# A change to a kernel

A Trainium2 kernel in raw Bass. Each change is traced through the code before it is run; then its result is given, and at the end why.

## The inputs

From the reference program:

~~~python
D_MODEL = 1024
BATCH = 1
SEQ = 512
DEPTH = 1
CHUNK = 64
HEAD_DIM = 64
N_HEADS_SB = 4
N_HEADS_CH = 8
CONV_CH = 256
CONV_WIDTH = 3
N_PREV_CHUNKS = 8
BAND = (N_PREV_CHUNKS + 1) * CHUNK
REL_CLIP = 128
Q_BLOCK = 128
D_SB = N_HEADS_SB * HEAD_DIM
D_CH = N_HEADS_CH * HEAD_DIM
D_MIX = D_SB + D_CH + CONV_CH
D_IN = 3 * D_SB + 3 * D_CH + 3 * CONV_CH
N_OUT_GROUPS = D_MIX // HEAD_DIM
D_FF = ((8 * D_MODEL // 3 + 255) // 256) * 256
EPS = 1e-6
CONV_CH_2 = D_MODEL
CONV_WIDTH_2 = 31
N_Q_HEADS = 16
N_KV_HEADS = 2
GROUP = N_Q_HEADS // N_KV_HEADS
ATTN_W = N_Q_HEADS * HEAD_DIM
KV_W = N_KV_HEADS * HEAD_DIM
WINDOW = 128
BLOCK = 128
ROPE_THETA = 10000.0
PEER_HEADS = 8
N_KEYS = 128
N_EXPERTS = N_KEYS * N_KEYS
PEER_DKEY = 256
PEER_DHALF = PEER_DKEY // 2
PEER_TOPK = 16
PEER_CHUNK = 128
IN_COLS = 2 * CONV_CH_2 + ATTN_W + 2 * KV_W + 2 * D_MODEL
NEG = -1e30
_drawn_inputs = setup_inputs
def setup_inputs(seed=0):
    out = dict(first_inputs(seed))
    for name, value in second_inputs(seed + 1).items():
        if name != "x":
            out[name + "_2"] = value
    return out
def setup_inputs(seed=0):
    import zlib
    import numpy as np
    out = dict(_drawn_inputs(seed))
    spreads = {}
    factors = {'q_norm_w': 4.404,
     'k_norm_w': 5.506,
     'out_norm_w': 3.567,
     'ffn_norm_w': 4.873,
     'norm1_g_2': 8.0,
     'b_in_2': 8.0,
     'conv_b_2': 64.0,
     'conv_ln_g_2': 64.0,
     'conv_ln_b_2': 64.0,
     'attn_sinks_2': 200.0,
     'norm2_g_2': 64.0,
     'final_g_2': 23.037}
    for name, (base, spread) in spreads.items():
        noise = np.random.default_rng([zlib.crc32(name.encode()), seed]).standard_normal(out[name].shape)
        drawn = base * np.exp(spread * noise) if base else spread * noise
        out[name] = __import__('jax').numpy.asarray(drawn.astype(out[name].dtype))
    for name, factor in factors.items():
        out[name] = (out[name] * factor).astype(out[name].dtype)
    return out
~~~

## The kernel

This version passes the check below. Parts that the changes do not touch are left out, as marked.

~~~python
from contextlib import ExitStack
import concourse.bass as bass
import numpy as np
from concourse import mybir
F32 = mybir.dt.float32
F32R = mybir.dt.float32r
F16 = mybir.dt.float16
I32 = mybir.dt.int32
U32 = mybir.dt.uint32
ALU = mybir.AluOpType
ACT = mybir.ActivationFunctionType
AX_X = mybir.AxisListType.X
P = 128
S = 512
D = 1024
KD = D // P
NT = S // P
EPS = 1e-6
HD = 64
# ... lines 20 to 29 left out
TAPS = 31
SWA_PAIRS = 8
PAIRS_PER_KV = 4
STEPS = 2 * NT
PH = 8
# ... lines 35 to 44 stand in the diff
_at = 0
for _n, _c in SLOTS:
    FIRST[_n] = _at
    _at += _c
N_SLOTS = _at
COUNT = dict(SLOTS)
U0, V0 = N_SLOTS, N_SLOTS + US
ALL_SLOTS = N_SLOTS + 2 * US
assert N_SLOTS % 2 == 0 and US % 2 == 0
# ... lines 54 to 60 stand in the diff
    VAT[_n] = _at
    _at += _c
NVEC = _at
SPLITS = ["n0", "gn", "n1", "n2", "ln", "at", "mg", "n3"]
def rolled(eng, n, unroll, body):
    full = n // unroll
    if full > 1:
        with eng.Fori(0, full) as i:
            for r in range(unroll):
                body(i * unroll + r, r)
    elif full == 1:
        for r in range(unroll):
            body(r, r)
    for r in range(n - full * unroll):
        body(full * unroll + r, r)
def build(nc, ins, out):
    with ExitStack() as ctx:
        def sb(name, shape, dt=F32):
            return ctx.enter_context(nc.sbuf_tensor(name, shape, dt))
        sems = {}
        def sem(name):
            if name not in sems:
                sems[name] = ctx.enter_context(nc.semaphore(name))
            return sems[name]
        cst = sb("cst", [P, len(CST), P])
        vec = sb("vec", [P, NVEC])
        ident, mean, iota, blk64, negtri, negone, rot = (cst[:, i, :] for i in range(len(CST)))
        def v(name, i=0, n=1):
            return vec[:, VAT[name] + i:VAT[name] + i + n]
        def vd(name, i, n=1):
            return vec[:, VAT[name]:VAT[name] + dict(VECS)[name]][:, bass.ds(i, n)]
        ps = ctx.enter_context(nc.psum_tensor("ps", [P, 8, S], F32))
        hh = sb("hh", [P, KD, S], F32R)
        hl = sb("hl", [P, KD, S], F32R)
        xT = sb("xT", [P, KD, S])
# ... lines 96 to 102 stand in the diff
        tmp = esb("tmp", [P, 2, S])
        sqb = esb("sqb", [P, 2, S])
        lnb = esb("lnb", [P, 2, S])
        one = ExitStack()
        z1 = esb("z1", [P, Z1_TILES, S], stack=one)
        yT = esb("yT", [P, KD, S], stack=one)
# ... lines 109 to 125 left out
        ffn = ExitStack()
# ... lines 127 to 130 left out
        two = ExitStack()
# ... lines 132 to 138 left out
        pos_in.close()
        kdup = esb("kdup", [P, 2, S], stack=two)
        rq = sqb
        rt = z2[:, GATE + 6:GATE + 8, :]
        ssc, spr, spt = (z2[:, GATE + 2 * i:GATE + 2 * i + 2, :].rearrange("p r (e n) -> p r e n", e=2)
# ... lines 144 to 154 stand in the diff
        topf = esb("topf", [P, 8, TOPK], stack=rout)
        best = esb("best", [P, 4, TOPK], stack=rout)
# ... lines 157 to 179 stand in the diff
            return w[:, b, :].rearrange("p (j n) -> p j n", j=2)[:, j, c * P:c * P + P]
        def vn(t):
            return vn_pairs[:, t // 2, (t % 2) * P:(t % 2) * P + P]
# ... lines 183 to 187 left out
        def tile_done(eng, name, s, half):
            if half:
                eng.wait_ge(sem("w_used"), s + (FIRST[name] + 3))
            else:
                eng.wait_ge(sem("mm_" + name), s + 1)
        def pass_by(eng, signal, count):
            eng.wait_ge(sem(signal), count)
            eng.sem_inc(sem("waits_past"), 1)
# ... lines 196 to 205 left out
        def bank_of(name, n):
            return (2 * FIRST[name] + n) % 4
        @block.sync
        def _(sp):
            for a in range(2):
                sp.dma_start(xT[:, 4 * a:4 * a + 4, :], ins["x"][:, 4 * a:4 * a + 4, :]).then_inc(sem(f"x_in{a}"), 16)
            def load(g, b):
# ... lines 213 to 229 stand in the diff
            def load_ahead(s, b):
                sp.wait_ge(sem("uv_lo"), s + 1)
                sp.dma_start(raw[:, b, :], ins["w_slots"][bass.ds(s + U0, 1), :, :].rearrange("g p n -> p (g n)")
                             ).then_inc(sem(f"w_raw{b}"), 16)
            def spill(s, b):
                sp.wait_ge(sem("a_ev"), s * 2 + 6)
                sp.dma_start(a_dram[bass.ds(s, 1), :, :].rearrange("s p n -> p (s n)"),
                             ast[:, 2 * b:2 * b + 2, :].rearrange("p j c -> p (j c)")).then_inc(sem(f"a_out{b}"), 16)
# ... lines 238 to 244 stand in the diff
                spill(s, b)
            load_ahead(2, 0)
            rolled(sp, US - 2, 2, loads_and_spills)
            loads_and_spills(US - 2, 0)
# ... lines 249 to 256 stand in the diff
                load_ahead(s + (US + 2), b)
                sp.wait_ge(sem("ga_lo"), s + 1)
                load_lists(s + 2, b)
            rolled(sp, US - 2, 2, load_values)
            for k in range(KD):
                sp.wait_ge(sem("y_t"), k + 1)
                sp.dma_start(out[:, k, :], pf[:, k, :]).then_inc(sem("out_done"), 16)
            sp.wait_ge(sem("out_done"), 16 * KD)
        @block.gpsimd
# ... lines 266 to 272 stand in the diff
                                   ).then_inc(sem("w_lo"), 1)
            def lows(a, b):
                rolled(pool, b - a, 2, lambda s, r: low(s + a, (a + r) % 2))
# ... lines 276 to 283 left out
            pool.dma_start(bt[:, :, :], ins["rel_tiles"].rearrange("h p m -> p h m")).then_inc(sem("bt_loaded"), 16)
# ... lines 285 to 302 left out
            with pool.Fori(0, FF_TILES // 2) as i:
                for q in range(2):
                    low(i * 2 + (FIRST["ffn"] + 2 + q), q)
                for q in range(2):
                    pool.wait_ge(sem("hid_h"), i * 2 + (q + 1))
                    pool.tensor_tensor(zt(hidl, i * 2 + q), hid[:, q, :], zt(hidh, i * 2 + q).bitcast(F32),
                                       ALU.subtract).then_inc(sem("hid_l"), 1)
# ... lines 310 to 322 left out
            def rotary(j, kv):
# ... lines 324 to 327 left out
                pool.tensor_tensor(rt[:, kv, :], rt[:, kv, :], csin[:, 1, :], ALU.mult).then_inc(sem("rq_a"), 1)
# ... lines 329 to 331 left out
                pool.tensor_tensor(rq[:, kv, :], rq[:, kv, :], rt[:, kv, :], ALU.add).then_inc(sem("rq"), 1)
            for kv in range(2):
                rotary(0, kv)
            def low_out(j, kv):
                pool.wait_ge(sem("sp_h"), j * 2 + (split_base("at") + kv + 1))
                k = j + kv * PAIRS_PER_KV
                pool.tensor_tensor(zt(hl, k), zt(z2, k), zt(hh, k).bitcast(F32), ALU.subtract).then_inc(sem("sp_l"), 1)
# ... lines 339 to 343 left out
                low_out(PAIRS_PER_KV - 1, kv)
            lows(FIRST["ao"] + 2, FIRST["out2"] + 2)
            split_low("mg")
# ... lines 347 to 365 stand in the diff
            act.dma_start(vec[:, :], ins["vec"]).then_inc(sem("c_loaded"), 16)
            def high(g, b):
                act.wait_ge(sem(f"w_raw{b}"), g * 8 + (16 - 8 * b))
                act.wait_ge(sem("w_used"), g + 1)
                act.activation(wh[:, b, :], raw[:, b, :], ACT.Copy).then_inc(sem("w_hi"), 1)
# ... lines 371 to 376 left out
            def highs(name):
                g0 = FIRST[name]
                rolled(act, COUNT[name], 2, lambda s, r: high(s + (g0 + 2), (g0 + r) % 2))
            def split_high(name):
                base = split_base(name)
                for k in range(KD):
                    act.wait_ge(sem("sp_t"), base + k + 1)
                    act.activation(hh[:, k, :], tmp[:, k % 2, :], ACT.Copy).then_inc(sem("sp_h"), 1)
            def rstd(ms, scratch, dst, done, count):
                act.activation(scratch, ms, ACT.Ln, bias=v("eps")).then_inc(sem(done + "_ln"), 1)
                act.wait_ge(sem(done + "_ln"), count)
                act.activation(dst, scratch, ACT.Exp, scale=-0.5).then_inc(sem(done + "_rs"), 1)
            def x_squares(n, k, x, ready, first, sq):
                act.wait_ge(sem(ready), first + k + 1)
# ... lines 391 to 397 left out
            def evacuate(name, first, last, tile, ahead=True):
                g0 = FIRST[name]
# ... lines 400 to 417 left out
            def z1_tile(n, bank):
                act.activation(zt(z1, n), ps[:, bank, :], ACT.Copy).then_inc(sem("ev_in1"), 1)
            evacuate("in1", 0, Z1_TILES, z1_tile)
            with act.Fori(0, SB_PAIRS) as p:
# ... lines 422 to 424 left out
                for e in range(2):
                    if e:
                        act.wait_ge(sem("sb_pv"), p * 2 + 1)
                    for q, b in enumerate(reversed(range(NT))):
# ... lines 429 to 433 left out
                        act.activation(ab[:, b, 0:w], ab[:, b, 0:w], ACT.Exp, scale=-1.0).then_inc(sem("sb_e"), 1)
                        act.wait_ge(sem("sb_e"), n)
                        act.activation(ab[:, b, 0:w], ab[:, b, 0:w], ACT.Ln, bias=v("one")).then_inc(sem("sb_l"), 1)
                    for q, b in enumerate(reversed(range(NT))):
# ... lines 438 to 440 left out
                        act.activation(ab[:, b, 0:w], ps[:, b, 0:w], ACT.Exp).then_inc(sem("sb_w0"), 1)
# ... lines 442 to 474 left out
            def step(p, r, last):
                if not last and r == 1:
                    squares(p + 1)
                if not last and r == 3:
                    rstds(p + 1)
                if not last or r + 1 < STEPS:
                    weights(*ahead(p, r, 1))
                turned_weights(p, r)
                if r == 1:
                    turned_values(p, 1)
                if r == NT + 1:
                    head_out(p, 0)
                    if not last:
                        turned_values(p + 1, 0)
                if r == STEPS - 1:
                    head_out(p, 1)
# ... lines 491 to 518 left out
            g0 = FIRST["ffn"]
# ... lines 520 to 559 left out
            for j in range(KD):
# ... lines 561 to 565 left out
                act.activation(hh[:, j, :], tmp[:, j % 2, :], ACT.Copy).then_inc(sem("sp_h"), 1)
# ... lines 567 to 571 left out
            def weights(j, r):
# ... lines 573 to 578 left out
                act.activation(st[:, 8:10], st[:, 4:6], ACT.Exp).then_inc(sem("sw_e"), 1)
# ... lines 580 to 586 left out
            def heads_out(j, kv):
                act.wait_ge(sem("sw_o"), j * STEPS + (kv * NT + NT + 2))
                act.activation(zt(z2, j + kv * PAIRS_PER_KV), ps[:, 4 + kv, :], ACT.Copy).then_inc(sem("sw_y"), 1)
# ... lines 590 to 592 left out
            def halves_out(j, kv):
# ... lines 594 to 596 left out
                act.activation(rt[:, kv, :], ps[:, 6 + kv, :], ACT.Copy).then_inc(sem("rh"), 1)
            def step(j, r, last):
                if not last and r % NT == 1:
                    halves_out(j + 1, r // NT)
                if not last or r + 1 < STEPS:
                    weights(*ahead(j, r, 1))
                turned_weights(j, r)
                if r == NT:
                    heads_out(j, 0)
                if r == STEPS - 1:
                    heads_out(j, 1)
# ... lines 608 to 610 left out
            act.wait_ge(sem("w_used"), FIRST["ao"] + 2)
# ... lines 612 to 618 left out
            def q_tile(n, bank):
                act.activation(zt(qT, n), ps[:, bank, :], ACT.Copy).then_inc(sem("ev_pq"), 1)
            evacuate("pq", 0, HC, q_tile)
            for n in range(NT * 4):
                act.wait_ge(sem("sc_mm"), n + 1)
                act.activation(sc[:, n // 4, 4 * (n % 4):4 * (n % 4) + 4, :],
                               ps[:, n % 2, :].rearrange("p (a n) -> p a n", a=4), ACT.Copy
                               ).then_inc(sem("sc_copied"), 1)
            def dots_out(s, b):
                act.wait_ge(sem(f"a_out{b}"), s * 8 + (16 - 8 * b))
                for j in range(2):
                    if j:
                        act.wait_ge(sem("w_used"), s + (U0 + 3))
                    else:
# ... lines 633 to 652 stand in the diff
                high(s + V0, b)
                value_weights(s, b)
            value_weights(0, 0)
            value_weights(1, 1)
            rolled(act, US - 2, 2, lambda s, b: values(s + 2, b))
# ... lines 658 to 660 left out
        def _(pe):
# ... lines 662 to 674 left out
            def slot_tiles(g, b, first_done, bank_free):
                pe.wait_ge(sem("w_lo"), g + 3)
                for half in range(2):
# ... lines 678 to 681 left out
                    last.then_inc(sem("w_used" if half else first_done), 1)
            def first_slot(g, b, split, first_done, bank_free, order=range(KD)):
# ... lines 684 to 686 left out
                for n, k in enumerate(order):
                    pe.wait_ge(sem("sp_l"), split_base(split) + n + 1 + 2)
                    for half in range(2):
                        last = three(ps[:, 2 * b + half, :], piece(wh, b, k, half), piece(wl, b, k, half),
                                     hh[:, k, :], hl[:, k, :], n == 0, n == KD - 1)
                        if n == KD - 1:
                            last.then_inc(sem("w_used" if half else first_done), 1)
            def gemm(name, split, freed=None, base=0, order=range(KD), then=None):
                g0 = FIRST[name]
                def bank_free(s, half):
                    pe.wait_ge(sem(freed or "ev_" + name), s * 2 + (half + 1 + base))
# ... lines 698 to 764 left out
            def values(p, r):
# ... lines 766 to 775 left out
            def step(p, r, last):
                if not last and r == 2:
                    mean_squares(p + 1)
                if not last and r == 3:
                    turn_values(p + 1)
                if not last or r + 3 < STEPS:
                    scores(*ahead(p, r, 3))
                values(p, r)
                if not last or r + 1 < STEPS:
                    turn(*ahead(p, r, 1))
# ... lines 786 to 805 left out
            g0 = FIRST["ffn"]
# ... lines 807 to 811 left out
            g0 = FIRST["down"]
# ... lines 813 to 866 left out
            def values(j, r):
# ... lines 868 to 877 left out
            def step(j, r, last):
                if not last and r % NT == 1:
                    halves(j + 1, r // NT)
                if not last or r + 3 < STEPS:
                    scores(*ahead(j, r, 3), 0)
                values(j, r)
                if not last or r + 3 < STEPS:
                    scores(*ahead(j, r, 3), 1)
                if not last or r + 1 < STEPS:
                    turn(*ahead(j, r, 1))
# ... lines 888 to 899 left out
            for n in range(NT * 4):
                t, c = n // 4, n % 4
                if n >= 2:
                    pe.wait_ge(sem("sc_copied"), n - 1)
                for a in range(4):
# ... lines 905 to 911 stand in the diff
                    for k in range(KD):
                        at_k = slice(j * D + k * P, j * D + k * P + P)
# ... lines 914 to 919 stand in the diff
                for j in range(2):
                    for c in range(KD):
                        at_c = slice(j * D + c * P, j * D + c * P + P)
                        last = three(ps[:, c, :], wh[:, b, at_c], wl[:, b, at_c], gah[:, b, j, :], gal[:, b, j, :],
                                     start and j == 0, stop and j == 1)
# ... lines 925 to 931 stand in the diff
            gather(US - 1, 1, stop=True)
            norm(4, fsq, bank=0)
        @block.vector
        def _(dve):
# ... lines 936 to 945 left out
            def chain(ins):
                nonlocal chained
                chained += 1
                ins.then_inc(sem("step"), 1)
                dve.wait_ge(sem("step"), chained)
# ... lines 951 to 967 left out
            for c in range(CV_TILES):
# ... lines 969 to 974 left out
                dve.tensor_tensor(y, y, z1[:, GB + c, :], ALU.mult).then_inc(sem("cv_y"), 1)
            with dve.Fori(0, SB_PAIRS) as p:
                dve.wait_ge(sem("sb_y"), p + 1)
                dve.tensor_copy(kst, zt(z1, p + KA)).then_inc(sem("sb_staged"), 1)
                dve.tensor_scalar(qst, zt(z1, p + QA), SCALE, None, ALU.mult).then_inc(sem("sb_staged"), 1)
                dve.tensor_copy(vts[:, :], zt(z1, p + VA)).then_inc(sem("sb_staged"), 1)
                for e in range(2):
                    for q, b in enumerate(reversed(range(NT))):
                        dve.wait_ge(sem("sb_l"), p * 8 + (4 * e + q + 1))
                        dve.scalar_tensor_tensor(spl[:, b, 0:S - b * P], ps[:, b, 0:S - b * P], 0.0,
                                                 ab[:, b, 0:S - b * P], ALU.max, ALU.add).then_inc(sem("sb_sp0"), 1)
            dve.wait_ge(sem("sb_y"), SB_PAIRS + 1)
            dve.wait_ge(sem("bt_ready"), 1)
            def normed(p, e):
# ... lines 989 to 991 left out
                for w, (src, dst, gain) in enumerate(((QB, cqst, "qn"), (KB, ckst, "kn"))):
                    dve.wait_ge(sem("ch_rs"), p * 2 + (w + 1))
                    dve.scalar_tensor_tensor(dst[h, :], zt(z1, p + src)[h, :], v(gain)[h, :], lnb[h, w, :], ALU.mult,
                                             ALU.mult).then_inc(sem("ch_qk"), 1)
# ... lines 996 to 1012 left out
            def step(p, r, last):
                if not last or r + 2 < STEPS:
                    shifted(*ahead(p, r, 2))
                if not last or r + 1 < STEPS:
                    divided(*ahead(p, r, 1))
                if not last and r in (NT - 1, NT + 2):
                    normed(p + 1, (r - NT + 1) // 3)
# ... lines 1020 to 1058 left out
            chain(dve.tensor_scalar(angle, angle, v("inv"), None, ALU.mult))
# ... lines 1060 to 1070 left out
            with dve.Fori(0, KD // 2) as i:
                dve.wait_ge(sem("ev_in2"), i * 2 + (GATE + 2 + 4))
                steps = TAPS + 1
# ... lines 1074 to 1088 left out
                for q in range(2):
                    dve.wait_ge(sem(f"cv2_{q}"), i * steps + steps)
# ... lines 1091 to 1109 left out
            chain(dve.tensor_scalar(nsink[:, :], v("sinks", 0, 2 * SWA_PAIRS), -1.0, None, ALU.mult))
# ... lines 1111 to 1116 left out
            def shifted(j, r):
# ... lines 1118 to 1130 left out
                dve.tensor_tensor(st[:, 4:6], st[:, 2:4], sink, ALU.subtract).then_inc(sem("sw_d"), 1)
            def divided(j, r):
# ... lines 1133 to 1135 left out
                dve.tensor_tensor(st[:, 10:12], st[:, 6:8], st[:, 8:10], ALU.add).then_inc(sem("sw_r"), 1)
                dve.wait_ge(sem("sw_r"), n * 2 + 1)
                dve.reciprocal(st[:, 12:14], st[:, 10:12]).then_inc(sem("sw_r"), 1)
# ... lines 1139 to 1141 left out
            def step(j, r, last):
                if not last or r + 2 < STEPS:
                    shifted(*ahead(j, r, 2))
                if not last or r + 1 < STEPS:
                    divided(*ahead(j, r, 1))
# ... lines 1147 to 1154 left out
            dve.wait_ge(sem("w_used"), FIRST["out2"] + 2)
            for n in range(KD):
                dve.wait_ge(sem("ev_ao"), 4 + n + 1)
                dve.wait_ge(sem("sp_l"), split_base("mg") + n + 1)
                dve.tensor_tensor(tmp[:, n % 2, :], z2[:, GATTN + n, :], z2[:, GCONV + n, :], ALU.add
                                  ).then_inc(sem("sp_t"), 1)
            add_to_x("out2")
            norm(3, "norm2", "n3")
            cand = cand_t[:, :].rearrange("p (h c) -> p h c", h=4)
            cand4 = cand_t[:, :].rearrange("p (h i j) -> p h i j", h=4, i=TOPK)
# ... lines 1165 to 1265 stand in the diff
                dve.wait_ge(sem("ga_hi"), s + 1)
                dve.tensor_tensor(gal[:, b, :, :], at[:, b, :, :], gah[:, b, :, :].bitcast(F32), ALU.subtract
                                  ).then_inc(sem("ga_lo"), 1)
            rolled(dve, US, 2, value_lows)
            for c in range(KD):
# ... lines 1271 to 1274 left out
                dve.tensor_tensor(xT[:, c, :], xT[:, c, :], ps[:, c, :], ALU.add).then_inc(sem("y_sum"), 1)
# ... lines 1276 to 1279 left out
def constants():
    i = np.arange(P)
    same64 = (i[:, None] // HD == i[None, :] // HD).astype(np.float32)
    half = HD // 2
# ... lines 1284 to 1298 left out
    return np.ascontiguousarray(np.stack([tables[n] for n in CST], axis=1).astype(np.float32))
def kernel(**inputs):
# ... lines 1301 to 1305 left out
    half = HD // 2
    inv = 10000.0 ** (-(np.arange(half, dtype=np.float32) * np.float32(2.0) / np.float32(HD)))
    packed = {
        "attn_norm": cols(a["attn_norm_w"][0]), "ffn_norm": cols(a["ffn_norm_w"][0]), "norm1": cols(a["norm1_g_2"][0]),
        "norm2": cols(a["norm2_g_2"][0]), "final": cols(a["final_g_2"]), "out_norm": cols(a["out_norm_w"][0]),
        "qn": np.tile(a["q_norm_w"][0], 2)[:, None], "kn": np.tile(a["k_norm_w"][0], 2)[:, None],
        "conv": a["conv_w"][0].reshape(3, CV_TILES, P).transpose(2, 1, 0).reshape(P, -1),
        "b_in": cols(a["b_in_2"][0]),
        "conv2": a["conv_w_2"][0].reshape(TAPS, KD, P).transpose(2, 1, 0).reshape(P, -1),
        "conv2_b": cols(a["conv_b_2"][0]), "ln_g": cols(a["conv_ln_g_2"][0]), "ln_b": cols(a["conv_ln_b_2"][0]),
# ... lines 1316 to 1322 stand in the diff
    far = np.clip(S - P + np.arange(P)[:, None] - np.arange(S)[None, :], -P, P) + P
    def by_cols(w):
        return w.reshape(KD, P, -1, 256).transpose(2, 1, 0, 3).reshape(-1, P, 2048)
    gate_up = np.stack([by_cols(a["w_gate"][0]), by_cols(a["w_up"][0])], axis=1).reshape(-1, P, 2048)
    down = a["w_down"][0].reshape(-1, 2, P, D).transpose(0, 2, 1, 3).reshape(-1, P, 2048)
# ... lines 1328 to 1330 left out
    assert [x.shape[0] for x in slots] == [c for _, c in SLOTS]
# ... lines 1332 to 1335 left out
    arrays = {
        "x": a["x"][0].reshape(S, KD, P).transpose(2, 1, 0), "cst": constants(), "vec": vec,
        "rel_tiles": a["rel_bias"][0][:, far], "positions": np.tile(a["positions_2"], (P, 1)),
# ... lines 1339 to 1343 left out
    ins = {n[3:]: nc.dram_tensor(n, x.shape, mybir.dt.from_np(x.dtype), kind="ExternalInput").ap()
# ... lines 1345 to 1349 left out
~~~

## The check

Each version is built for the chip and then run in the instruction-level simulator with its race detector on. The run must end, and the outputs must be finite and agree with the reference within bounds. A version can fail by a data race, a semaphore race, a deadlock, NaN or inf, wrong values, a read of memory that it has not written, or a refusal by the build. The simulator fills memory that was never written with NaN and refuses most reads of bytes that still belong to an earlier tile. The race detector takes semaphore waits and drains, with what follows from them, as order. Queue order serves between TensorE's matmuls and transposes, except in the row-tile case below; on another engine it does not order a compute instruction's write after an earlier compute instruction's read, whatever the distance. It also counts as data races, when nothing orders them, two engines on one PSUM bank and 32-partition quadrant, reads included; two matmuls from different row tiles of one tiling mode into one bank and quadrant; and two Pool instructions in which different Q7 cores both read or both write the same 16 partitions, the cores being counted from each operand's start partition. A wait on an engine's compute instruction covers its earlier compute instructions. Most reads of SBUF or PSUM bytes last written under another tensor's name are refused, padding included.

## Change 1, to the kernel above

~~~diff
--- before.py
+++ after.py
@@ -35,10 +35,16 @@
 HC = 2 * PH
 NKEYS = 128
 TOPK = 16
-UNITS = 2 * NT
 US = NKEYS // 2
-UNIT_LOADS = 4
-CLEARS = 32
+TB = 8
+BATCHES = S // TB
+CHUNK_T = 64
+CHUNKS = S // CHUNK_T
+PER_CHUNK = CHUNK_T // TB
+GATE_SCALE = 2.0 ** 15
+TS = 24
+TAB0 = TS + 2
+TAB_SLOTS = BATCHES // 2
 SLOTS = [("in1", Z1_TILES // 2), ("out1", 4), ("ffn", FF_TILES), ("down", FF_TILES // 2),
          ("in2", Z2_TILES // 2), ("co", 4), ("ao", 4), ("out2", 4), ("pq", 8)]
 FIRST = {}
@@ -54,7 +60,7 @@
 CST = ["ident", "mean", "iota", "blk64", "negtri", "negone", "rot"]
 VECS = [("attn_norm", 8), ("ffn_norm", 8), ("norm1", 8), ("norm2", 8), ("final", 8), ("out_norm", 8),
         ("qn", 1), ("kn", 1), ("conv", 6), ("b_in", Z2_TILES), ("conv2", TAPS * 8), ("conv2_b", 8),
-        ("ln_g", 8), ("ln_b", 8), ("sinks", 16), ("inv", 1), ("eps", 1), ("one", 1), ("token", NT)]
+        ("ln_g", 8), ("ln_b", 8), ("sinks", 16), ("inv", 1), ("eps", 1), ("one", 1)]
 VAT = {}
 _at = 0
 for _n, _c in VECS:
@@ -96,7 +102,6 @@
         raw = sb("raw", [P, 2, 2048])
         wh = sb("wh", [P, 2, 2048], F32R)
         wl = sb("wl", [P, 2, 2048], F32R)
-        zeros = sb("zeros", [P, S // 2])
         early = ExitStack()
         def esb(name, shape, dt=F32, stack=None):
             return (stack or early).enter_context(nc.sbuf_tensor(name, shape, dt))
@@ -144,11 +149,13 @@
                          for i in range(3))
         vn_pairs = tmp[:, :, 2 * P:4 * P]
         two.close()
+        hold = ExitStack()
+        ast = esb("ast", [P, 4, S], stack=hold)
+        sel = esb("sel", [P, NT, 3, PH * TOPK], stack=hold)
         rout = ExitStack()
         qT = esb("qT", [P, HC, S], stack=rout)
         skT = esb("skT", [P, HC, P], stack=rout)
         sc = esb("sc", [P, NT, HC, NKEYS], stack=rout)
-        ast = esb("ast", [P, 4, S], stack=rout)
         cand_t = esb("cand_t", [P, 4 * TOPK * TOPK], stack=rout)
         top = esb("top", [P, 8, TOPK], stack=rout)
         topi = esb("topi", [P, 8, TOPK], U32, stack=rout)
@@ -157,23 +164,29 @@
         bpos = esb("bpos", [P, 4, TOPK], U32, stack=rout)
         bab = esb("bab", [P, 2, 4 * TOPK], U32, stack=rout)
         bfl = esb("bfl", [P, 2, 4 * TOPK], stack=rout)
-        den = esb("den", [P, 2, 4], stack=rout)
-        picked = esb("picked", [P, 2, 4 * TOPK], stack=rout)
-        eidx = esb("eidx", [P, UNITS, 4 * TOPK], U32, stack=rout)
-        gate = esb("gate", [P, UNITS, 4 * TOPK], stack=rout)
+        den = esb("den", [P, 2, NT * PH], stack=rout)
         rout.close()
-        early.close()
+        tab = ExitStack()
+        stage = esb("stage", [P, 2, NKEYS, CHUNK_T], stack=tab)
+        slot_t = esb("slot_t", [P, 5, S], stack=tab)
+        gate16 = esb("gate16", [P, S], F16, stack=tab)
+        iota16 = esb("iota16", [P, NKEYS], F16, stack=tab)
+        tab.close()
         lists = ExitStack()
         at = esb("at", [P, 2, 2, S], stack=lists)
-        tt = esb("tt", [P, 2, 2, S], stack=lists)
+        tt = esb("tt", [P, 2, CHUNKS, 2, CHUNK_T], stack=lists)
         gah = esb("gah", [P, 2, 2, S], F32R, stack=lists)
         gal = esb("gal", [P, 2, 2, S], F32R, stack=lists)
         pf = esb("pf", [P, KD, S], stack=lists)
+        fsq, fln = at[:, 0, :, :], at[:, 1, :, :]
         lists.close()
-        fsq, fln = at[:, 0, :, :], tt[:, 0, :, :]
+        hold.close()
+        early.close()
+        hots = ExitStack()
+        oh = esb("oh", [P, 2, TB, 3 * NKEYS], F16, stack=hots)
+        hots.close()
         a_dram = nc.dram_tensor("a_spill", [US, P, 2 * S], F32).ap()
-        t_dram = nc.dram_tensor("gate_table", [NKEYS * NKEYS * S, 1], F32).ap()
-        t_rows = t_dram.rearrange("(r c) o -> r (c o)", c=S)
+        t_dram = nc.dram_tensor("gate_table", [CHUNKS, P, NKEYS * CHUNK_T], F32).ap()
         def piece(w, b, k, half):
             return w[:, b, :].rearrange("p (k n) -> p k n", k=KD)[:, k, half * P:half * P + P]
         def piece_down(w, b, j, c):
@@ -213,17 +226,7 @@
                 sp.wait_ge(sem("w_lo"), g + 1)
                 sp.dma_start(raw[:, b, :], ins["w_slots"][bass.ds(g, 1), :, :].rearrange("g p n -> p (g n)")
                              ).then_inc(sem(f"w_raw{b}"), 16)
-            def load_and_clear(g, b):
-                load(g, b)
-                part = bass.ds((g - FIRST["ffn"]) * (NKEYS * NKEYS // CLEARS), NKEYS * NKEYS // CLEARS)
-                sp.dma_start(t_rows[part, :].rearrange("(p n) (h c) -> p (n h) c", p=P, h=2),
-                             zeros[:, :].unsqueeze(1).to_broadcast([P, 2 * NKEYS * NKEYS // CLEARS // P, S // 2])
-                             ).then_inc(sem("t_clear"), 16)
-            g0 = FIRST["ffn"]
-            rolled(sp, g0, 2, load)
-            sp.wait_ge(sem("zeros"), 1)
-            rolled(sp, CLEARS, 2, lambda g, r: load_and_clear(g + g0, r))
-            rolled(sp, N_SLOTS - g0 - CLEARS, 2, lambda g, r: load(g + (g0 + CLEARS), r))
+            rolled(sp, N_SLOTS, 2, load)
             sp.dma_start(skT[:, :, :], ins["sub_keys"]).then_inc(sem("sk_loaded"), 16)
             for g in (U0, U0 + 1):
                 load(g, g % 2)
@@ -238,7 +241,8 @@
             def load_lists(s, b):
                 sp.dma_start(at[:, b, :, :].rearrange("p j c -> p (j c)"),
                              a_dram[bass.ds(s, 1), :, :].rearrange("s p n -> p (s n)")).then_inc(sem(f"at_in{b}"), 16)
-                sp.dma_start(tt[:, b, :, :], t_rows[bass.ds(s * 2 * P, 2 * P), :].rearrange("(j p) c -> p j c", p=P)
+                sp.dma_start(tt[:, b, :, :, :].rearrange("p q j c -> p q (j c)"),
+                             t_dram[:, :, bass.ds(s * 2 * CHUNK_T, 2 * CHUNK_T)].rearrange("q p n -> p q n")
                              ).then_inc(sem(f"tt_in{b}"), 16)
             def loads_and_spills(s, b):
                 load_ahead(s + 3, 1 - b)
@@ -249,8 +253,8 @@
             spill(US - 1, 1)
             for b in range(2):
                 sp.wait_ge(sem(f"a_out{b}"), 16 * (US // 2 + 1))
-            for m in range(UNITS):
-                sp.wait_ge(sem(f"listed{m}"), 16 * 4 * TOPK)
+            for r in range(2):
+                sp.wait_ge(sem(f"t_out{r}"), 16 * (CHUNKS // 2))
             for b in range(2):
                 load_lists(b, b)
             def load_values(s, b):
@@ -266,7 +270,6 @@
         def _(pool):
             for name in ("w_lo", "sp_l", "hid_l", "uv_lo"):
                 pool.sem_inc(sem(name), 2)
-            pool.memset(zeros[:, :], 0.0).then_inc(sem("zeros"), 1)
             def low(g, b):
                 pool.wait_ge(sem("w_hi"), g + 1)
                 pool.tensor_tensor(wl[:, b, :], raw[:, b, :], wh[:, b, :].bitcast(F32), ALU.subtract
@@ -347,19 +350,11 @@
             lows(FIRST["out2"] + 2, FIRST["pq"] + 2)
             split_low("n3")
             lows(FIRST["pq"] + 2, N_SLOTS)
-            pool.wait_ge(sem("t_clear"), 16 * CLEARS)
-            for m in range(UNITS):
-                pool.wait_ge(sem("gate"), m + 1)
-                for h in range(4):
-                    if h:
-                        pool.wait_ge(sem(f"listed{m}"), 16 * TOPK * h)
-                    elif m % 2:
-                        pool.wait_ge(sem(f"listed{m - 1}"), 16 * TOPK * 4)
-                    for k in range(h * TOPK, (h + 1) * TOPK):
-                        pool.indirect_dma_start(
-                            out=t_dram, out_offset=bass.IndirectOffsetOnAxis(ap=eidx[:, m, k:k + 1], axis=0),
-                            in_=gate[:, m, k:k + 1], in_offset=None, compute_op=ALU.add
-                        ).then_inc(sem(f"listed{m}"), 16)
+            def low_u(s, b):
+                pool.wait_ge(sem("w_hi"), s + (U0 + 1))
+                pool.tensor_tensor(wl[:, b, :], raw[:, b, :], wh[:, b, :].bitcast(F32), ALU.subtract
+                                   ).then_inc(sem("uv_lo"), 1)
+            rolled(pool, US, 2, low_u)
         @block.scalar
         def _(act):
             act.dma_start(cst[:, :, :], ins["cst"]).then_inc(sem("c_loaded"), 16)
@@ -633,20 +628,35 @@
                         act.wait_ge(sem("a_mm"), s + 1)
                     act.activation(ast[:, 2 * b + j, :], ps[:, 4 + 2 * b + j, :], ACT.Gelu).then_inc(sem("a_ev"), 1)
                 high(s + (U0 + 2), b)
-            def unit_exp(m):
-                act.wait_ge(sem("tk_unit"), m + 1)
-                act.preload_act_table(ACT.Exp)
-                act.activation(gate[:, m, :], gate[:, m, :], ACT.Exp).then_inc(sem("gate_e"), 1)
-                act.preload_act_table(ACT.Gelu)
             act.preload_act_table(ACT.Gelu)
-            rolled(act, 2, 2, dots_out)
-            for m in range(UNITS):
-                rolled(act, UNIT_LOADS, 2, lambda s, b: dots_out(s + (2 + m * UNIT_LOADS), b))
-                unit_exp(m)
-            s0 = 2 + UNITS * UNIT_LOADS
-            rolled(act, US - s0, 2, lambda s, b: dots_out(s + s0, b))
+            rolled(act, TS, 2, dots_out)
+            act.wait_ge(sem("tk_unit"), 2 * NT)
+            act.preload_act_table(ACT.Exp)
+            act.activation(sel[:, :, 2, :], sel[:, :, 2, :], ACT.Exp).then_inc(sem("gt_e"), 1)
+            act.preload_act_table(ACT.Gelu)
+            dots_out(TS, 0)
+            for a in range(3):
+                act.wait_ge(sem("slot_mm"), a + 1)
+                act.activation(slot_t[:, a, :], ps[:, a, :], ACT.Copy).then_inc(sem("slot_t"), 1)
+            act.wait_ge(sem("slot_t"), 3)
+            act.activation(gate16[:, :], slot_t[:, 2, :], ACT.Copy).then_inc(sem("slot_t"), 1)
+            dots_out(TS + 1, 1)
+            def table_out(q):
+                act.wait_ge(sem("ev_tab"), 2 * PER_CHUNK * (q + 1))
+                act.dma_start(t_dram[q, :, :], stage[:, q % 2, :, :].rearrange("p e c -> p (e c)")
+                              ).then_inc(sem(f"t_out{q % 2}"), 16)
+            rolled(act, 4, 2, lambda s, b: dots_out(s + TAB0, b))
+            for q in range(CHUNKS):
+                s0 = TAB0 + 4 * (q + 1)
+                dots_out(s0, 0)
+                table_out(q)
+                if q < CHUNKS - 1:
+                    dots_out(s0 + 1, 1)
+                    rolled(act, 2, 2, lambda s, b: dots_out(s + s0 + 2, b))
+            dots_out(s0 + 1, 1)
+            rolled(act, US - s0 - 2, 2, lambda s, b: dots_out(s + s0 + 2, b))
             def value_weights(s, b):
-                act.wait_ge(sem("ga"), s + 1)
+                act.wait_ge(sem("ga"), s * 2 + 2)
                 act.wait_ge(sem("w_used"), s + (V0 + 1))
                 act.activation(gah[:, b, :, :], at[:, b, :, :], ACT.Copy).then_inc(sem("ga_hi"), 1)
             def values(s, b):
@@ -905,7 +915,7 @@
                     last = nc.tensor.matmul(ps[:, n % 2, a * P:a * P + P], qT[:, 4 * c + a, t * P:t * P + P],
                                             skT[:, 4 * c + a, :], start=True, stop=True)
                 last.then_inc(sem("sc_mm"), 1)
-            def dots(s, b):
+            def dots(s, b, then=None):
                 pe.wait_ge(sem("uv_lo"), s + 3)
                 for j in range(2):
                     pe.wait_ge(sem("a_ev"), s * 2 + (j + 1))
@@ -914,6 +924,8 @@
                         last = three(ps[:, 4 + 2 * b + j, :], wh[:, b, at_k], wl[:, b, at_k], hh[:, k, :], hl[:, k, :],
                                      k == 0, k == KD - 1)
                     last.then_inc(sem("w_used" if j else "a_mm"), 1)
+                    if then:
+                        then(j)
             def gather(s, b, start=False, stop=False):
                 pe.wait_ge(sem("uv_lo"), s + (US + 3))
                 pe.wait_ge(sem("ga_lo"), s + 1)
@@ -925,7 +937,29 @@
                         if stop and j == 1 and c < KD - 1:
                             last.then_inc(sem("v_sum"), 1)
                 last.then_inc(sem("w_used"), 1)
-            rolled(pe, US, 2, dots)
+            def table(n, r):
+                pe.wait_ge(sem("oh"), n + 1)
+                pe.wait_ge(sem("ev_tab"), n * 2)
+                for t in range(TB):
+                    last = nc.tensor.matmul(ps[:, t // 2, 2 * NKEYS * (t % 2):2 * NKEYS * (t % 2) + 2 * NKEYS],
+                                            oh[:, r, t, 0:NKEYS], oh[:, r, t, NKEYS:], start=True, stop=True)
+                    if t % 4 == 3:
+                        last.then_inc(sem("tab_mm"), 1)
+            def dots_and_table(s, b):
+                dots(s + TAB0, b, lambda j: table(s * 2 + j, j))
+            rolled(pe, TS + 1, 2, dots)
+            pe.wait_ge(sem("gt"), 1)
+            for a in range(3):
+                for t in range(NT):
+                    last = nc.tensor.transpose(ps[:, a, t * P:t * P + P], sel[:, t, a, :], ident)
+                last.then_inc(sem("slot_mm"), 1)
+            dots(TS + 1, 1)
+            pe.wait_ge(sem("slot_t"), 3)
+            dots_and_table(0, 0)
+            dots_and_table(1, 1)
+            rolled(pe, TAB_SLOTS - 2, 2, lambda s, b: dots_and_table(s + 2, b))
+            s0 = TAB0 + TAB_SLOTS
+            rolled(pe, US - s0, 2, lambda s, b: dots(s + s0, b))
             pe.wait_ge(sem("a_ev"), 2 * US + 4)
             gather(0, 0, start=True)
             rolled(pe, US - 2, 2, lambda s, b: gather(s + 1, 1 - b))
@@ -1165,101 +1199,117 @@
             pairs = top[:, :, :].rearrange("p (h c) k -> p h c k", c=2)
             keys = topf[:, :, :].rearrange("p (h c) k -> p h c k", c=2)
             grid = [P, 4, TOPK, TOPK]
-            def low(s, b):
-                dve.wait_ge(sem("w_hi"), s + (U0 + 1))
-                dve.tensor_tensor(wl[:, b, :], raw[:, b, :], wh[:, b, :].bitcast(F32), ALU.subtract
-                                  ).then_inc(sem("uv_lo"), 1)
-            def gates(m):
-                dve.wait_ge(sem("gate_e"), m + 1)
-                g = gate[:, m, :].rearrange("p (h k) -> p h k", k=TOPK)
-                chain(dve.tensor_reduce(den[:, 0, :], g, AX_X, ALU.add))
-                chain(dve.reciprocal(den[:, 1, :], den[:, 0, :]))
-                dve.tensor_tensor(g, g, den[:, 1, :].unsqueeze(2).to_broadcast([P, 4, TOPK]), ALU.mult
-                                  ).then_inc(sem("gate"), 1)
-            steps = 0
-            def step(ins):
-                nonlocal steps
-                steps += 1
-                ins.then_inc(sem("tk"), 1)
-            def settle():
-                pass_by(dve, "tk", steps)
-            def sixteen(rows, vals, idx, n, between):
-                for a in range(n):
-                    step(dve.max(out=vals[:, a, 0:8], in_=rows[:, a, :]))
-                settle()
-                for a in range(n):
-                    step(dve.max_index(idx[:, a, 0:8], vals[:, a, 0:8], rows[:, a, :]))
-                settle()
-                between(0)
-                for a in range(n):
-                    step(dve.match_replace(out=rows[:, a, :], in_to_replace=vals[:, a, 0:8],
-                                           in_values=rows[:, a, :], imm_value=-3.0e38))
-                settle()
-                for a in range(n):
-                    step(dve.max(out=vals[:, a, 8:16], in_=rows[:, a, :]))
-                settle()
-                between(1)
-                for a in range(n):
-                    step(dve.max_index(idx[:, a, 8:16], vals[:, a, 8:16], rows[:, a, :]))
-                settle()
-            def unit(m):
-                t, half = m // 2, m % 2
-                first = 2 + m * UNIT_LOADS
-                def between_keys(i):
-                    if i:
-                        low(first, 0)
-                def between_pairs(i):
-                    low(first + 1 + i, 1 - i)
-                    if i and m:
-                        gates(m - 1)
-                dve.wait_ge(sem("sc_copied"), 4 * t + 2 * half + 2)
-                sixteen(sc[:, t, 8 * half:8 * half + 8, :], top, topi, 8, between_keys)
+            def unit(t, half, count):
+                steps = 0
+                def step(ins):
+                    nonlocal steps
+                    steps += 1
+                    ins.then_inc(sem("tk"), 1)
+                def settle():
+                    pass_by(dve, "tk", count + steps)
+                def sixteen(rows, vals, idx, n):
+                    for a in range(n):
+                        step(dve.max(out=vals[:, a, 0:8], in_=rows[:, a, :]))
+                    settle()
+                    for a in range(n):
+                        step(dve.max_index(idx[:, a, 0:8], vals[:, a, 0:8], rows[:, a, :]))
+                    settle()
+                    for a in range(n):
+                        step(dve.match_replace(out=rows[:, a, :], in_to_replace=vals[:, a, 0:8],
+                                               in_values=rows[:, a, :], imm_value=-3.0e38))
+                    settle()
+                    for a in range(n):
+                        step(dve.max(out=vals[:, a, 8:16], in_=rows[:, a, :]))
+                    settle()
+                    for a in range(n):
+                        step(dve.max_index(idx[:, a, 8:16], vals[:, a, 8:16], rows[:, a, :]))
+                    settle()
+                pass_by(dve, "sc_copied", t * 4 + (2 * half + 2))
+                sixteen(sc[:, t, 8 * half:8 * half + 8, :], top, topi, 8)
                 step(dve.tensor_copy(topf[:, :, :], topi[:, :, :]))
                 step(dve.tensor_tensor(cand4, pairs[:, :, 0, :].unsqueeze(3).to_broadcast(grid),
                                        pairs[:, :, 1, :].unsqueeze(2).to_broadcast(grid), ALU.add))
                 settle()
-                sixteen(cand, best, bpos, 4, between_pairs)
+                sixteen(cand, best, bpos, 4)
                 where = bpos[:, :, :].rearrange("p h k -> p (h k)")
                 step(dve.tensor_scalar(bab[:, 0, :], where, 4, None, ALU.logical_shift_right))
                 step(dve.tensor_scalar(bab[:, 1, :], where, TOPK - 1, None, ALU.bitwise_and))
                 settle()
                 step(dve.tensor_copy(bfl[:, :, :], bab[:, :, :]))
                 settle()
+                chosen = sel[:, t, :, half * 4 * TOPK:(half + 1) * 4 * TOPK]
                 for c in range(2):
-                    spot = bfl[:, c, :].rearrange("p (h k) -> p h k", h=4)
-                    step(dve.tensor_tensor(cand4, spot.unsqueeze(3).to_broadcast(grid),
+                    at = bfl[:, c, :].rearrange("p (h k) -> p h k", h=4)
+                    step(dve.tensor_tensor(cand4, at.unsqueeze(3).to_broadcast(grid),
                                            iota[:, 0:TOPK].unsqueeze(1).unsqueeze(1).to_broadcast(grid),
                                            ALU.is_equal))
                     settle()
                     step(dve.tensor_tensor(cand4, cand4, keys[:, :, c, :].unsqueeze(2).to_broadcast(grid), ALU.mult))
                     settle()
-                    step(dve.tensor_reduce(picked[:, c, :], cand_t[:, :].rearrange("p (s j) -> p s j", j=TOPK), AX_X,
-                                           ALU.add))
+                    step(dve.tensor_reduce(chosen[:, c, :], cand_t[:, :].rearrange("p (s j) -> p s j", j=TOPK), AX_X, ALU.add))
                     settle()
-                low(first + 3, 1)
-                step(dve.tensor_scalar(picked[:, 1, :], picked[:, 1, :], float(S), v("token", t), ALU.mult, ALU.add))
-                settle()
-                step(dve.scalar_tensor_tensor(picked[:, 0, :], picked[:, 0, :], float(NKEYS * S), picked[:, 1, :],
-                                              ALU.mult, ALU.add))
-                settle()
-                step(dve.tensor_copy(eidx[:, m, :], picked[:, 0, :]))
-                step(dve.tensor_tensor(gate[:, m, :].rearrange("p (h k) -> p h k", h=4), best[:, :, :],
+                step(dve.tensor_tensor(chosen[:, 2, :].rearrange("p (h k) -> p h k", h=4), best[:, :, :],
                                        best[:, :, 0:1].to_broadcast([P, 4, TOPK]), ALU.subtract))
                 settle()
                 dve.sem_inc(sem("tk_unit"), 1)
-            for s in range(2):
-                low(s, s)
-            for m in range(UNITS):
-                unit(m)
-            s0 = 2 + UNITS * UNIT_LOADS
-            for q in range(4):
-                low(s0 + q, q % 2)
-            gates(UNITS - 1)
-            rolled(dve, US - s0 - 4, 2, lambda s, b: low(s + (s0 + 4), b))
+                return steps
+            UNIT_STEPS = 5 * 8 + 2 + 5 * 4 + 3 + 6 + 1
+            for t in range(NT):
+                for half in range(2):
+                    n = unit(t, half, (2 * t + half) * UNIT_STEPS)
+                    assert n == UNIT_STEPS
+            dve.wait_ge(sem("gt_e"), 1)
+            gates = sel[:, :, 2, :].rearrange("p t (h k) -> p t h k", k=TOPK)
+            sums = den[:, 0, :].rearrange("p (t h) -> p t h", t=NT)
+            rec = den[:, 1, :].rearrange("p (t h) -> p t h", t=NT)
+            chain(dve.tensor_reduce(sums, gates, AX_X, ALU.add))
+            chain(dve.reciprocal(rec, sums))
+            chain(dve.tensor_scalar(rec, rec, GATE_SCALE, None, ALU.mult))
+            dve.tensor_tensor(gates, gates, rec.unsqueeze(3).to_broadcast([P, NT, PH, TOPK]), ALU.mult
+                              ).then_inc(sem("gt"), 1)
+            dve.wait_ge(sem("slot_t"), 4)
+            chain(dve.tensor_copy(iota16[:, :], iota))
+            chain(dve.tensor_copy(slot_t[:, 3, :], gate16[:, :]))
+            chain(dve.tensor_tensor(slot_t[:, 4, :], slot_t[:, 2, :], slot_t[:, 3, :], ALU.subtract))
+            def hot(n):
+                if n >= 2:
+                    dve.wait_ge(sem("tab_mm"), 2 * (n - 1))
+                for t in range(TB):
+                    c = n * TB + t
+                    dve.tensor_scalar(oh[:, n % 2, t, 0:NKEYS], iota16[:, :], slot_t[:, 1, c:c + 1], None, ALU.is_equal
+                                      ).then_inc(sem("oh_part"), 1)
+                    dve.tensor_scalar(oh[:, n % 2, t, NKEYS:2 * NKEYS], iota16[:, :], slot_t[:, 0, c:c + 1],
+                                      slot_t[:, 3, c:c + 1], ALU.is_equal, ALU.mult).then_inc(sem("oh_part"), 1)
+                    dve.tensor_scalar(oh[:, n % 2, t, 2 * NKEYS:3 * NKEYS], iota16[:, :], slot_t[:, 0, c:c + 1],
+                                      slot_t[:, 4, c:c + 1], ALU.is_equal, ALU.mult
+                                      ).then_inc(sem("oh" if t == TB - 1 else "oh_part"), 1)
+            def table_sums(n):
+                q = n // PER_CHUNK
+                if q >= 2 and n % PER_CHUNK == 0:
+                    dve.wait_ge(sem(f"t_out{q % 2}"), 16 * (q // 2))
+                for a in range(2):
+                    dve.wait_ge(sem("tab_mm"), 2 * n + a + 1)
+                    both = ps[:, 2 * a:2 * a + 2, :].rearrange("p b (t w e) -> p (b t) e w", t=2, w=2)
+                    c = n % PER_CHUNK * TB + 4 * a
+                    dve.tensor_reduce(stage[:, q % 2, :, c:c + 4].rearrange("p e c -> p c e"), both, AX_X, ALU.add
+                                      ).then_inc(sem("ev_tab"), 1)
+            hot(0)
+            hot(1)
+            for n in range(BATCHES):
+                table_sums(n)
+                if n + 2 < BATCHES:
+                    hot(n + 2)
+            def low(s, b):
+                dve.wait_ge(sem("w_hi"), s + (U0 + 1))
+                dve.tensor_tensor(wl[:, b, :], raw[:, b, :], wh[:, b, :].bitcast(F32), ALU.subtract
+                                  ).then_inc(sem("uv_lo"), 1)
             def weigh(s, b):
                 dve.wait_ge(sem(f"at_in{b}"), s * 8 + (16 - 8 * b))
                 dve.wait_ge(sem(f"tt_in{b}"), s * 8 + (16 - 8 * b))
-                dve.tensor_tensor(at[:, b, :, :], at[:, b, :, :], tt[:, b, :, :], ALU.mult).then_inc(sem("ga"), 1)
+                for j in range(2):
+                    values = at[:, b, j, :].rearrange("p (q c) -> p q c", q=CHUNKS)
+                    dve.scalar_tensor_tensor(values, values, 1.0 / GATE_SCALE, tt[:, b, :, j, :], ALU.mult, ALU.mult
+                                             ).then_inc(sem("ga"), 1)
             def value_lows(s, b):
                 weigh(s, b)
                 low(s + US, b)
@@ -1316,7 +1366,6 @@
         "sinks": np.tile(a["attn_sinks_2"], (P, 1)),
         "inv": np.tile(inv.astype(np.float32), P // half)[:, None],
         "eps": np.full((P, 1), EPS, np.float32), "one": np.ones((P, 1), np.float32),
-        "token": np.arange(S, dtype=np.float32).reshape(NT, P).T,
     }
     vec = np.concatenate([packed[n] for n, _ in VECS], axis=1)
     assert vec.shape == (P, NVEC)
~~~

### Trace

1. Hunks in order.
 - Constants: TB=8, BATCHES=64, CHUNKS=8, PER_CHUNK=8, TS=24, TAB0=26, TAB_SLOTS=32. `token` and `zeros` go.
 - SBUF: `hold` (ast, sel), `tab` (stage, slot_t, gate16, iota16) over `rout`, a new `tt` shape, `fln` on at[:,1], `oh` over `early`; the DRAM table becomes [8,128,8192].
 - sync: clearing is removed, `load_lists` reads new strides, and the waits are on `t_out0/1`.
 - gpsimd: memset and scatter go; `low_u` is added.
 - scalar: one Exp, three slot copies, gate16, `table_out`; `ga` waits double.
 - tensor: transposes into banks 0-2, `table` into banks 0-3.
 - vector: `unit` is rewritten; gates, `hot`, `table_sums` and a two-part `weigh` are added.

2. Space, in bytes per partition. cst 3584, vec 389*4=1556, six 16384 buffers 98304, tmp/sqb/lnb 12288: 115732. hold is 8192+6144=14336, giving 130068. qT 32768, skT 8192, sc 32768, cand_t 4096 give 207892. The small tiles are 512*3+256+256+512+512+256=3328, giving 211220. The Trainium skill gives about 208 KiB usable, 212992. The old total is about 210.5 thousand, so growth is about 720 bytes. Lines 109-125 are left out and could hold another early tile; on the printed lines it fits.

3. Does `oh` overrun what follows? 2*8*384*2=12288 bytes, exactly tmp, sqb and lnb, the first three early tiles. ast and sel lie above. Last users of those three belong to the n3 norm and split; `split_low("n3")` on Pool leads by sp_l to PE, sc_mm, sc_copied, then DVE's `pass_by(dve, "sc_copied", ...)`. Earlier ACT, PE, Pool and DVE readers are behind that chain.

4. Does `tab` clobber live `rout` data? stage takes offsets 0-65536, slot_t to 75776, gate16 to 76800, iota16 to 77056. qT, skT and sc end at 73728 and cand_t at 77824, so den and the small tiles are untouched. ACT writes slot_t after slot_mm, PE having waited `gt`, which follows all unit work. DVE writes stage and iota16 after `slot_t` 4. Ordered.

5. Unit counting: 5*8=40, then 2, 20, 3, 6 and 1 give 72 = UNIT_STEPS, as the assert requires. Each dependent pair has `settle()`; with `count` 0, 72, ..., 504 the waits follow the running tk count. tk_unit reaches 8 = 2*NT. `at` inside `unit` is a local name. sel is fully written: two reduces and the subtract per half, four t, two halves, so Exp and the transposes read no unwritten bytes.

6. Gates: Exp covers [P,4,128]; DVE waits gt_e; sums are [P,4,8], and each chain waits. The transpose of sel[:,t,a,:] puts slots on partitions, tokens on columns. ACT copies bank a while PE writes bank a+1, so no bank meets. `slot_t` 3 precedes gate16, and the fourth increment comes from gate16. DVE waits 4, then chains the high part and the remainder.

7. Does fp16 overflow or lose too much? A gate is at most 1, scaled to 32768, below fp16's largest value. High plus remainder keeps about 22 bits; iota to 127 is exact. One-hot products are summed in fp32 in PSUM, and repeated experts from different heads add there. `weigh` divides by 32768.

8. Table indices: the stationary operand compares key 1, so the output partition is the second key; columns are the first key, high then low. t=0..7 go to bank t//2, 256 columns each, two per bank. Both start; the second clears bits only, and nothing accumulates later. `table_sums` a=0 views banks 0,1 as four tokens, [P,4,128,2], into stage columns c..c+3, c = n%8*8+4a. The old row was key0*128+key1; the load takes columns 2s*64 to 2s*64+127 with partition key 1, j selecting key0 parity. It matches.

9. Table synchronisation. n=0: oh 1, ev_tab 0; banks 0-2 were freed by `slot_t` 3, bank 3 long before. n=1 waits ev_tab 2, both sums of batch 0. Sum a=0 waits tab_mm 2n+1, while PE writes only banks 2,3. `hot(2)` waits tab_mm 2, the end of table(0), before reusing half 0. n=63 waits ev_tab 126 and oh 64. r=j equals n%2.

10. Stage reuse: n=16 (q=2) waits t_out0 16, chunk 0's DMA; n=56 (q=7) waits t_out1 48, chunks 1,3,5. `table_out(q)` waits 16(q+1) sums. SP waits 64 on each, four DMAs each, before at/tt overwrite stage. gah, gal and pf writes come after those loads.

11. Can the engines block each other? PE runs dots 0-24 before `gt`, and ACT does 0-23 before tk_unit; dots(24) needs a_ev 50 = 4+2*23, met by dots_out(22), and high(U0+24), also there. Loads and `low_u` do not depend on DVE. dots_out(24) precedes the slot copies, and PE has issued dots(24) first. Gate16 precedes dots_out(25), so the first `hot` can run. Chunk 0 ends in slot 29; ACT does dots_out(30), then table_out(0). dots(30) half 1 follows table(8), needing ev_tab 16, which DVE reaches alone. table(17), slot 34, needs sums 16, which wait t_out0 from slot 30. At q=7, slot 58 is plain dots, table_out(7) waits 128 from slot 57, and ACT continues 59, 60-63. PE's last six are 58-63. No cycle.

12. uv_lo has two producers, Pool then DVE: can one wait be met by either? PE dots(63) waits 66 = 2+64. DVE's first value low follows at_in0, from SP's loads after spill(63), after dots(63). So Pool's 64 are all in first. wl and raw reuse stays behind w_hi, w_used and uv_lo.

13. Value phase: two `ga` increments per slot match `s * 2 + 2`; views [P,8,64] agree for at and tt. tt is reloaded after ga_lo s+1. Gather's banks 0-3 are freed by ga_lo, after table_sums(63) on DVE; banks 4-7 by a_ev 132. fsq/fln halves of at are idle once the gathers finish.

14. Operand legality: Pool touches SBUF only, DVE reads PSUM as the single tensor input and writes SBUF, both pointer scalars are fp32, and patterns have at most three free dims. The riskiest access is `stage` reuse against its outgoing DMA, closed by `dve.wait_ge(sem(f"t_out{q % 2}"), 16 * (q // 2))`. The remaining doubt is space in left-out lines and builder rules; the forecast is a pass.

Verdict before the run: it passes the check (chance of passing: 80 in 100).

### Result

The version passed the check. It also gave the right result on a Trainium2 chip.

## Why change 1 passed

A near version was refused by the build:

~~~text
AssertionError: scalar_tensor_tensor: in0 lowers to [[2048, 128], [64, 8], [512, 2], [1, 64]], which has 3 free dimensions of more than one element; the compiler back end takes at most two besides the partition dimension (contiguous dimensions merge: slice or rearrange the operand so that they do, or issue one scalar_tensor_tensor per outer index) (the compiler back end: "ScalarTensorTensor instruction requires 2D or 3D inputs")
  line 1319, in _: rolled(dve, US, 2, value_lows)
  line 76, in rolled: body(i * unroll + r, r)
  line 1314, in value_lows: weigh(s, b)
  line 1311, in weigh: dve.scalar_tensor_tensor(values, values, 1.0 / GATE_SCALE, tt[:, b, :, :, :], ALU.mult, ALU.mult
~~~

From that version to this one (the hunks that bear on the fault; 3 others are left out):

~~~diff
--- before.py
+++ after.py
@@ -657,5 +657,5 @@
             rolled(act, US - s0 - 2, 2, lambda s, b: dots_out(s + s0 + 2, b))
             def value_weights(s, b):
-                act.wait_ge(sem("ga"), s + 1)
+                act.wait_ge(sem("ga"), s * 2 + 2)
                 act.wait_ge(sem("w_used"), s + (V0 + 1))
                 act.activation(gah[:, b, :, :], at[:, b, :, :], ACT.Copy).then_inc(sem("ga_hi"), 1)
@@ -1308,7 +1307,8 @@
                 dve.wait_ge(sem(f"at_in{b}"), s * 8 + (16 - 8 * b))
                 dve.wait_ge(sem(f"tt_in{b}"), s * 8 + (16 - 8 * b))
-                values = at[:, b, :, :].rearrange("p j (q c) -> p q j c", q=CHUNKS)
-                dve.scalar_tensor_tensor(values, values, 1.0 / GATE_SCALE, tt[:, b, :, :, :], ALU.mult, ALU.mult
-                                         ).then_inc(sem("ga"), 1)
+                for j in range(2):
+                    values = at[:, b, j, :].rearrange("p (q c) -> p q c", q=CHUNKS)
+                    dve.scalar_tensor_tensor(values, values, 1.0 / GATE_SCALE, tt[:, b, :, j, :], ALU.mult, ALU.mult
+                                             ).then_inc(sem("ga"), 1)
             def value_lows(s, b):
                 weigh(s, b)
~~~

The multiply in `weigh` could most easily have broken. The table is loaded as `tt` of shape [P, 2, 8, 2, 64], with the chunk outside the parity j, while `at` holds j outside the token. Taken in one instruction, the view "p q j c" of `at[:, b, :, :]` steps 64, 512 and 1 with counts 8, 2 and 64. No two of those dims merge, so three free dims remain. The near version issued exactly that, and the build refused it: the message prints `[[2048, 128], [64, 8], [512, 2], [1, 64]]` and says that `scalar_tensor_tensor` takes at most two free dims besides the partition. That rule comes from the message.

In this version `for j in range(2):` takes one j at a time. `at[:, b, j, :]` split by q is 512 contiguous elements, and `tt[:, b, :, j, :]` steps 128 over eight chunks and 1 over 64, so each operand has at most two free dims.

Two instructions now raise `ga` twice per slot, and `act.wait_ge(sem("ga"), s * 2 + 2)` covers both halves before `gah` is copied from `at`. The table's buffer reuse is kept by `dve.wait_ge(sem(f"t_out{q % 2}"), 16 * (q // 2))`.

The trace in hindsight. The forecast was right. Step 13 sets down the per-j views and the doubled `ga` wait, but it takes them as a count and does not ask why the multiply is split. Step 14's "patterns have at most three free dims" is true of the printed operands, but three is the wrong limit for this instruction: `scalar_tensor_tensor` takes two, and the views in `weigh` have at most two. Steps 9 to 11 hold when recounted: `ev_tab` 126 for the last batch, `t_out1` 48 at n=56, 64 on each `t_out` semaphore. The pass settles the doubt about space in the left-out lines, in steps 2 and 14, and the doubt about builder rules in step 14.

To carry over. When a change gives an operand of `scalar_tensor_tensor` a new layout, merge its contiguous dims and count the free dims left against two; if the instruction is split to fit, recount every wait on its semaphore.
